# Query projection done in one sweep over the weight rows, with the prepared output-projection weight sums rescheduled and extended by one block

A Trainium2 kernel in Tile, reviewed for correctness before it was run.

## The reference

~~~python
import math
import jax, jax.numpy as jnp
from jax import lax
import numpy as np
D_MODEL = 2048
BATCH = 1
SEQ = 256
DEPTH = 1
CHUNK = 64
N_MIXERS = 2
EPS = 1e-6
GLA_HEADS = 4
GLA_KEY_WIDTH = D_MODEL // 2
GLA_VAL_WIDTH = D_MODEL
GLA_DK = GLA_KEY_WIDTH // GLA_HEADS
GLA_DV = GLA_VAL_WIDTH // GLA_HEADS
GLA_GATE_RANK = 16
GLA_GATE_TEMP = 16.0
GLA_IN_WIDTH = 2 * GLA_KEY_WIDTH + 2 * GLA_VAL_WIDTH + GLA_GATE_RANK
S5_WIDTH = D_MODEL // 2
S5_GROUP = 16
S5_GROUPS = S5_WIDTH // S5_GROUP
S5_STATE = 64
S5_DT_MIN = 1e-3
S5_DT_MAX = 1e-1
S5_EIG_CLIP = -1e-4
MLP_HIDDEN = 4 * D_MODEL
kernel_name = "hybrid_gla_s5_stream_block"
def _rmsnorm(x, g):
    xf = x.astype(jnp.float32)
    y = xf * lax.rsqrt(jnp.mean(xf * xf, axis=-1, keepdims=True) + EPS)
    return (y * g.astype(jnp.float32)).astype(x.dtype)
def _gla_mixer(h, w_in, w_gate_up, b_gate, o_norm, w_out):
    bsz, seq, _ = h.shape
    nc = seq // CHUNK
    proj = h @ w_in
    q, k, v, r, g_low = jnp.split(
        proj,
        [GLA_KEY_WIDTH, 2 * GLA_KEY_WIDTH, 2 * GLA_KEY_WIDTH + GLA_VAL_WIDTH,
         2 * GLA_KEY_WIDTH + 2 * GLA_VAL_WIDTH], axis=-1)
    log_a = jax.nn.log_sigmoid((g_low @ w_gate_up + b_gate).astype(jnp.float32)) / GLA_GATE_TEMP
    def to_chunks(t, dh):
        return t.reshape(bsz, nc, CHUNK, GLA_HEADS, dh).transpose(1, 0, 3, 2, 4).astype(jnp.float32)
    qc = to_chunks(q, GLA_DK) * (GLA_DK ** -0.5)
    kc = to_chunks(k, GLA_DK)
    vc = to_chunks(v, GLA_DV)
    ac = to_chunks(log_a, GLA_DK)
    cum = jnp.cumsum(ac, axis=3)
    total = cum[:, :, :, -1:, :]
    k_dec = kc * jnp.exp(total - cum)
    chunk_decay = jnp.exp(total[:, :, :, 0, :])
    def step(state, xs):
        q_c, k_c, v_c, d_c = xs
        state = d_c[..., None] * state + jnp.einsum('bhck,bhcv->bhkv', k_c, v_c)
        return state, jnp.einsum('bhck,bhkv->bhcv', q_c, state)
    s0 = jnp.zeros((bsz, GLA_HEADS, GLA_DK, GLA_DV), jnp.float32)
    _, o = lax.scan(step, s0, (qc, k_dec, vc, chunk_decay))
    o = o * lax.rsqrt(jnp.mean(o * o, axis=-1, keepdims=True) + EPS) * o_norm.astype(jnp.float32)
    o = o.transpose(1, 0, 3, 2, 4).reshape(bsz, seq, GLA_VAL_WIDTH).astype(h.dtype)
    return (o * jax.nn.silu(r)) @ w_out
def _s5_mixer(h, w_in, lam_re, lam_im, log_dt, b_re, b_im, c_re, c_im, d_skip, w_out):
    bsz, seq, _ = h.shape
    u = (h @ w_in).astype(jnp.float32)
    ug = u.reshape(bsz, seq, S5_GROUPS, S5_GROUP)
    lr = jnp.minimum(lam_re.astype(jnp.float32), S5_EIG_CLIP)
    li = lam_im.astype(jnp.float32)
    dt = jnp.exp(log_dt.astype(jnp.float32))[:, None]
    mag = jnp.exp(lr * dt)
    ang = li * dt
    ab_re = mag * jnp.cos(ang)
    ab_im = mag * jnp.sin(ang)
    den = lr * lr + li * li
    nr = ab_re - 1.0
    f_re = (nr * lr + ab_im * li) / den
    f_im = (ab_im * lr - nr * li) / den
    br = b_re.astype(jnp.float32)
    bi = b_im.astype(jnp.float32)
    bb_re = f_re[..., None] * br - f_im[..., None] * bi
    bb_im = f_re[..., None] * bi + f_im[..., None] * br
    bu_re = jnp.einsum('gnc,blgc->blgn', bb_re, ug)
    bu_im = jnp.einsum('gnc,blgc->blgn', bb_im, ug)
    a_re = jnp.broadcast_to(ab_re, bu_re.shape)
    a_im = jnp.broadcast_to(ab_im, bu_im.shape)
    def combine(e1, e2):
        a1r, a1i, b1r, b1i = e1
        a2r, a2i, b2r, b2i = e2
        return (a2r * a1r - a2i * a1i,
                a2r * a1i + a2i * a1r,
                a2r * b1r - a2i * b1i + b2r,
                a2r * b1i + a2i * b1r + b2i)
    _, _, x_re, x_im = lax.associative_scan(combine, (a_re, a_im, bu_re, bu_im), axis=1)
    y = (jnp.einsum('gcn,blgn->blgc', c_re.astype(jnp.float32), x_re)
         - jnp.einsum('gcn,blgn->blgc', c_im.astype(jnp.float32), x_im))
    y = y.reshape(bsz, seq, S5_WIDTH) + d_skip.astype(jnp.float32) * u
    y = jax.nn.gelu(y).astype(h.dtype)
    val, gate = jnp.split(y @ w_out, 2, axis=-1)
    return val * jax.nn.sigmoid(gate)
def _sq_relu_mlp(h, w_up, w_down):
    a = jax.nn.relu(h @ w_up)
    return (a * a) @ w_down
def setup_inputs(seed: int = 0) -> dict:
    key = jax.random.key(seed)
    ks = jax.random.split(key, 24)
    n_gla = len(range(0, DEPTH, N_MIXERS))
    n_s5 = len(range(1, DEPTH, N_MIXERS))
    res_scale = (2 * DEPTH) ** -0.5
    def nrm(k, shape, scale):
        return jax.random.normal(k, shape, jnp.float32) * scale
    def gain(k, shape):
        return 1.0 + 0.02 * jax.random.normal(k, shape, jnp.float32)
    lam_im0 = math.pi * jnp.arange(S5_STATE, dtype=jnp.float32)
    return {
        'x': jax.random.normal(ks[0], (BATCH, SEQ, D_MODEL), jnp.float32),
        'gla_norm': gain(ks[1], (n_gla, D_MODEL)),
        'gla_w_in': nrm(ks[2], (n_gla, D_MODEL, GLA_IN_WIDTH), D_MODEL ** -0.5),
        'gla_w_gate_up': nrm(ks[3], (n_gla, GLA_GATE_RANK, GLA_KEY_WIDTH), GLA_GATE_RANK ** -0.5),
        'gla_b_gate': 1.0 + 0.1 * jax.random.normal(ks[4], (n_gla, GLA_KEY_WIDTH), jnp.float32),
        'gla_o_norm': gain(ks[5], (n_gla, GLA_DV)),
        'gla_w_out': nrm(ks[6], (n_gla, GLA_VAL_WIDTH, D_MODEL), GLA_VAL_WIDTH ** -0.5 * res_scale),
        's5_norm': gain(ks[7], (n_s5, D_MODEL)),
        's5_w_in': nrm(ks[8], (n_s5, D_MODEL, S5_WIDTH), D_MODEL ** -0.5),
        's5_lam_re': -0.5 + 0.01 * jax.random.normal(ks[9], (n_s5, S5_GROUPS, S5_STATE), jnp.float32),
        's5_lam_im': lam_im0 + 0.01 * jax.random.normal(ks[10], (n_s5, S5_GROUPS, S5_STATE), jnp.float32),
        's5_log_dt': jax.random.uniform(ks[11], (n_s5, S5_GROUPS), jnp.float32,
                                        minval=math.log(S5_DT_MIN), maxval=math.log(S5_DT_MAX)),
        's5_b_re': nrm(ks[12], (n_s5, S5_GROUPS, S5_STATE, S5_GROUP), (2 * S5_GROUP) ** -0.5),
        's5_b_im': nrm(ks[13], (n_s5, S5_GROUPS, S5_STATE, S5_GROUP), (2 * S5_GROUP) ** -0.5),
        's5_c_re': nrm(ks[14], (n_s5, S5_GROUPS, S5_GROUP, S5_STATE), (2 * S5_STATE) ** -0.5),
        's5_c_im': nrm(ks[15], (n_s5, S5_GROUPS, S5_GROUP, S5_STATE), (2 * S5_STATE) ** -0.5),
        's5_d': jax.random.normal(ks[16], (n_s5, S5_WIDTH), jnp.float32),
        's5_w_out': nrm(ks[17], (n_s5, S5_WIDTH, 2 * D_MODEL), S5_WIDTH ** -0.5 * res_scale),
        'mlp_norm': gain(ks[18], (DEPTH, D_MODEL)),
        'mlp_w_up': nrm(ks[19], (DEPTH, D_MODEL, MLP_HIDDEN), D_MODEL ** -0.5),
        'mlp_w_down': nrm(ks[20], (DEPTH, MLP_HIDDEN, D_MODEL), MLP_HIDDEN ** -0.5 * res_scale),
        'final_norm': gain(ks[21], (D_MODEL,)),
    }
def reference(x, gla_norm, gla_w_in, gla_w_gate_up, gla_b_gate, gla_o_norm, gla_w_out,
              s5_norm, s5_w_in, s5_lam_re, s5_lam_im, s5_log_dt, s5_b_re, s5_b_im,
              s5_c_re, s5_c_im, s5_d, s5_w_out, mlp_norm, mlp_w_up, mlp_w_down, final_norm):
    h = x
    for i in range(DEPTH):
        j = i // N_MIXERS
        if i % N_MIXERS == 0:
            h = h + _gla_mixer(_rmsnorm(h, gla_norm[j]), gla_w_in[j], gla_w_gate_up[j],
                               gla_b_gate[j], gla_o_norm[j], gla_w_out[j])
        else:
            h = h + _s5_mixer(_rmsnorm(h, s5_norm[j]), s5_w_in[j], s5_lam_re[j], s5_lam_im[j],
                              s5_log_dt[j], s5_b_re[j], s5_b_im[j], s5_c_re[j], s5_c_im[j],
                              s5_d[j], s5_w_out[j])
        h = h + _sq_relu_mlp(_rmsnorm(h, mlp_norm[i]), mlp_w_up[i], mlp_w_down[i])
    return _rmsnorm(h, final_norm)
_drawn_inputs = setup_inputs
def setup_inputs(seed=0):
    import zlib
    import numpy as np
    out = dict(_drawn_inputs(seed))
    spreads = {}
    factors = {'gla_norm': 3.213,
     'gla_b_gate': 2.736,
     'gla_o_norm': 6.637,
     'mlp_norm': 12.239,
     'final_norm': 7.629}
    for name, (base, spread) in spreads.items():
        noise = np.random.default_rng([zlib.crc32(name.encode()), seed]).standard_normal(out[name].shape)
        drawn = base * np.exp(spread * noise) if base else spread * noise
        out[name] = __import__('jax').numpy.asarray(drawn.astype(out[name].dtype))
    for name, factor in factors.items():
        out[name] = (out[name] * factor).astype(out[name].dtype)
    return out
~~~

## The kernel before

This version passed the check below.

Parts that the change does not touch are left out, as marked.

~~~python
from collections import deque
from contextlib import ExitStack, contextmanager
import concourse.bass as bass
import concourse.tile as tile
from concourse import mybir
from concourse._compat import with_exitstack
from concourse.masks import make_identity
F32 = mybir.dt.float32
F32R = mybir.dt.float32r
AF = mybir.ActivationFunctionType
ALU = mybir.AluOpType
P = 128
T = 256
NT = T // P
X_FORMED = (0, 1, 4)
D = 2048
KT = D // P
HEADS = 4
DK = 256
DV = 512
KEYW = HEADS * DK
RANK = 16
CHUNK = 64
GATE_TEMP = 16.0
HID = 8192
EPS = 1e-6
G = 1024
GT = 512
WMAX = G + RANK
SLOT = 1088
WRAP = 16
ROW = 320
CUT = 12
OFF = 48
EVEN = (5, 6)
MR = 2 * GT
ROUNDS = HID // MR
WARM = 8
FINE = 3
@with_exitstack
def tile_gla_mlp(ctx, tc, x, xt, cols, w_vg, w_in, w_gate, w_out, w_up, w_down, final_norm, out):
    nc = tc.nc
    const = ctx.enter_context(tc.tile_pool(name="const", bufs=1))
    big = ctx.enter_context(tc.tile_pool(name="big", bufs=2))
    mid = ctx.enter_context(tc.tile_pool(name="mid", bufs=1))
    shared = ctx.enter_context(tc.tile_pool(name="shared", bufs=1))
    wpool = ctx.enter_context(tc.tile_pool(name="wpool", bufs=5))
    tmp = ctx.enter_context(tc.tile_pool(name="tmp", bufs=2))
    st = ctx.enter_context(tc.tile_pool(name="st", bufs=3))
    psum = ctx.enter_context(tc.tile_pool(name="psum", bufs=1, space=bass.MemoryType.PSUM))
    dram = ctx.enter_context(tc.tile_pool(name="dram", bufs=1, space=bass.MemoryType.DRAM))
    acc_free, aux_free = deque(range(6)), deque([6, 7])
    def psum_bank(i, name="acc"):
        return psum.tile([P, 512], F32, tag=f"b{i}", name=name)
    def acc_banks(n):
        acc_free.rotate(-n)
        return [psum_bank(acc_free[k - n]) for k in range(n)]
    def aux_bank():
        aux_free.rotate(-1)
        return psum_bank(aux_free[-1], "aux")
    side, jobs = deque(), deque()
    def pump(n=1):
        with tc.issue_after(last_hi[0].ins), tc.issue_after(last_lo[0].ins):
            for _ in range(n):
                if side:
                    side.popleft()()
            if jobs:
                jobs.popleft()()
    def flush():
        while side:
            side.popleft()()
    last_mm, newest, ordered = [None], [None], [False]
    last_load, last_hi, last_lo, last_sum, last_end = [None], [None], [None], [None], [None]
# ... lines 74 to 80 left out
    def slots():
        return [wpool.tile([P, SLOT], F32R, tag=i, name=i) for i in ("hi", "lo")]
# ... lines 83 to 92 left out
    def raw_tile():
        if n_raw[0] is not None:
            n_raw[0] += 1
            if n_raw[0] % 7 == 0:
                return wpool.tile([P, G], F32, tag="more", name="raw", bufs=1)
        return wpool.tile([P, WMAX], F32, tag="raw", name="raw", bufs=6)
    def weights(src, n, pieces=None, room=None, gap=None):
        to = room or slots()
        raw = raw_tile()
        loads, pieces = pieces or ([(0, n)], [(0, n)])
        for s in (slice(*p) for p in loads):
            dst = raw[:, s]
            if len(src.shape) == 3:
                dst = dst.rearrange("p (i c) -> p i c", i=2)
                with ExitStack() as order:
                    if n_raw[0] == 7:
                        order.enter_context(tc.issue_after(last_load[0].ins))
                    last_load[0] = nc.sync.dma_start(out=dst, in_=src)
                between = SLOT - OFF - 2 * GT if gap else 0
                to = [a[:, OFF - between : OFF + 2 * GT + between].rearrange("p (i c) -> p i c", i=2)[:, :, between:] for a in to]
                copy_hi(to[0], dst)
                with ExitStack() as order:
# ... lines 115 to 121 left out
    def halves(o, x, w, first, last):
        n = w.shape[-1]
        for c in range(0, n, T) if n % T == 0 else (0,):
            m = slice(c, c + T) if n % T == 0 else slice(0, n)
            newest[0] = nc.tensor.matmul(o[:, m], x, w[:, m], start=first and c == 0, stop=last, skip_group_check=True).ins
    def natural(row, source, n, cuts, pumps=1, ahead=None, order=range(KT)):
        acc = acc_banks(NT * len(cuts))
        acc = [acc[t * len(cuts) : (t + 1) * len(cuts)] for t in range(NT)]
        for step, kt in enumerate(order):
            wh, wl = weights(source(kt), n, ahead and ahead(kt))
            terms = lambda t: [(row(kt, t)[x], (wh, wl)[y]) for x, y in ((0, 0), (0, 1), (1, 0))]
            if ahead and step == 0:
                for c, (lo, hi) in enumerate(cuts):
                    for i in (0, 2, 1):
                        for t in range(NT):
                            s, w = terms(t)[i]
                            halves(acc[t][c], s, w[:, lo:hi], i == 0, False)
            else:
                odd = [c for c, (lo, hi) in enumerate(cuts) if (hi - lo) % T]
                for group in ([c for c in range(len(cuts)) if c not in odd], odd):
                    for t in range(NT):
                        for i, (s, w) in enumerate(terms(t)):
                            for c in group:
                                lo, hi = cuts[c]
                                halves(acc[t][c], s, w[:, lo:hi], step == 0 and i == 0, step == KT - 1 and i == 2)
            if step < KT - 1:
                pump(pumps)
        return acc
    def pair_of(w, kp, c0, even):
        return weights(w[2 * kp * P : 2 * (kp + 1) * P, c0 : c0 + GT].rearrange("(i p) c -> p i c", p=P), 2 * GT, gap=kp in even)
    def turned(row, w, c0, even=(0,), acc=None):
        acc = acc or acc_banks(GT // P // 2)
        for kp in range(KT // 2):
            wh, wl = pair_of(w, kp, c0, even)
            for i in range(2):
                kt = 2 * kp + i
                ah, al = row(kt)
                for j in range(GT // P):
                    s = slice(j * P, (j + 1) * P)
                    o = acc[j // 2][:, j % 2 * T : (j % 2 + 1) * T]
                    for n, (u, m) in enumerate(((wh, ah), (wh, al), (wl, ah))):
                        nc.tensor.matmul(
                            o, u[:, i, s], m, start=kt == 0 and n == 0 and j % 2 == 0,
                            stop=kt == KT - 1 and n == 2, skip_group_check=True,
                        )
                if kt < KT - 1:
                    pump()
        return acc
    def weight_sums(u):
        nc.vector.tensor_tensor(u[:, 2], u[:, 0], u[:, 2], op=ALU.subtract)
        return nc.vector.tensor_tensor(u[:, 1::2], u[:, 1::2], u[:, 2:3].to_broadcast([P, 2, T]), op=ALU.subtract)
    MADE_OUT = ((1, 1), (2, 1), (3, 1), (3, 6))
    MADE_DOWN = ()
    MADE_AT = ((2,), (4,), (2,), (10,))
    made = {}
    def make_sums(key, src):
        made[key] = dram.tile([2, P, G], F32, tag=f"made{len(made)}", name="made")
        raw, to = [], []
        def high():
            raw.append(raw_tile()[:, :G])
            with tc.issue_after(last_load[0].ins):
                last_load[0] = nc.sync.dma_start(out=raw[0].rearrange("p (i c) -> p i c", i=2), in_=src)
            u = raw[0].rearrange("p (f s) -> p f s", f=4)
            nc.vector.tensor_tensor(u[:, 0], u[:, 0], u[:, 1], op=ALU.add)
            weight_sums(u)
            to.extend(slots())
            nc.scalar.copy(to[0][:, :G], raw[0])
            nc.gpsimd.dma_start(out=made[key][0], in_=to[0][:, :G].bitcast(F32))
        def low():
            nc.vector.tensor_tensor(to[1][:, :G], raw[0], to[0][:, :G].bitcast(F32), op=ALU.subtract)
            nc.gpsimd.dma_start(out=made[key][1], in_=to[1][:, :G].bitcast(F32))
        return high, low
    def make_all():
        pair = lambda w, c0, g: w[c0 : c0 + 2 * P, g * GT : (g + 1) * GT].rearrange("(i p) c -> p i c", p=P)
        todo = [make_sums((None, g, kp), pair(w_out, 2 * kp * P, g)) for g, kp in MADE_OUT]
        todo += [make_sums((ROUNDS - 1, g, kp), pair(w_down, (ROUNDS - 1) * MR + 2 * kp * P, g)) for g, kp in MADE_DOWN]
        for places in MADE_AT:
            now = [lambda: None] * (KT - 1)
            for at in places:
                now[at], now[at + 1] = todo.pop(0)
# ... lines 202 to 217 left out
    def group(src_of, banks, sum_ids, order, summed, between, row, at_of, combine, put, filled=True, ready_of=lambda kp: None, rows_of={}):
# ... lines 219 to 223 left out
        def product(bank, o, a, w, n, last=False):
            for x in a[: 2 - n]:
                for d in range(0, w.shape[-1], T):
                    newest[0] = nc.tensor.matmul(
                        bank[:, o + d : o + d + T], x, w[:, d : d + T],
                        start=(not filled or bank in sums_banks) and bank.name not in begun, stop=last, skip_group_check=True,
                    ).ins
                    begun.add(bank.name)
# ... lines 232 to 236 left out
        for step, kp in enumerate(order):
# ... lines 238 to 241 left out
            if ready is not None:
                if not made_o:
                    made_o.extend(big.tile([P, 4 * G + 64], F32R, tag="C", name="pre")[:, : 4 * G].rearrange("p (b i c) -> b p i c", b=2, i=2))
# ... lines 245 to 255 left out
            else:
                last_load[0] = nc.sync.dma_start(out=raw.rearrange("p (i c) -> p i c", i=2), in_=src)
            w = parts(raw, 2 * GT, slots(), [(T * by, 2 * GT)])
            if by:
                if not sums_banks:
                    sums_banks.extend(psum_bank(i) for i in sum_ids)
                at = at_of(kp)
                p16, p57 = sums_banks
# ... lines 264 to 277 left out
            if by:
                def pending(u=raw, at=at, final=kp == [k for k in order if k in summed][-1], to=ready):
                    if not to:
                        to = slots()
                        for a in range(2):
                            copy_hi(*(x.rearrange("p (f s) -> p f s", f=4)[:, a::2] for x in (to[0][:, :G], u)))
# ... lines 284 to 292 left out
    HALF = [(0, 512), (512, 1024)]
    def even_at(a, b):
        order = [kt for kt in range(KT) if kt not in EVEN]
        order.insert(a, EVEN[0])
        order.insert(b, EVEN[1])
        return order
    def rows(w, c0, n=G, r0=0):
        return lambda kt: w[r0 + kt * P : r0 + (kt + 1) * P, c0 : c0 + n]
    colt = const.tile([P, 44], F32, name="colt")
    nc.scalar.dma_start(out=colt, in_=cols)
    g1 = lambda kt: colt[:, kt : kt + 1]
    g2 = lambda kt: colt[:, KT + kt : KT + kt + 1]
    go = lambda i: colt[:, 2 * KT + i : 2 * KT + i + 1]
    bg = lambda i: colt[:, 2 * KT + 4 + i : 2 * KT + 5 + i]
    ones = const.tile([P, P], F32, name="ones")
    nc.vector.memset(ones, 1.0)
    warm = aux_bank()
    for _ in range(WARM):
        nc.tensor.matmul(warm[:, :P], ones, ones, start=True, stop=True)
    one = const.tile([P, 1], F32, name="one")
    nc.scalar.copy(one, ones[:, :1])
    ident = const.tile([P, P], F32, name="ident")
    make_identity(nc, ident)
    mhalf = const.tile([P, 33], F32, name="mhalf")[:, :1]
    nc.gpsimd.memset(mhalf, -0.5)
    zz = big.tile([P, 2, 8, T], F32, tag="C", name="zz")
    kab = big.tile([P, 2, 8, T], F32, tag="C", name="kab")
    xs = [
        [
            big.tile([P, n * ROW + 64], F32R, tag=k + i, name="x" + k, bufs=1)[:, OFF : OFF + n * ROW].rearrange("p (k t) -> p k t", t=ROW)
            for i in "hl"
        ]
        for k, n in (("A", CUT), ("E", KT - CUT))
    ]
    def x_row(kt, lo, hi):
        return [a[:, kt - CUT * (kt >= CUT), lo:hi] for a in xs[kt >= CUT]]
    stream_x = lambda kt: x_row(kt, WRAP, WRAP + T)
    xe_gt = mid.tile([P, 4 * T], F32R, tag="ee", name="xe_gt")
    xe = xe_gt[:, : 2 * T].rearrange("p (i k s) -> p i k s", i=2, k=2)
# ... lines 332 to 337 left out
    def wrap_input(part, lo, hi):
        h, l = (a[:, lo:hi] for a in xs[part])
        nc.scalar.copy(h[:, :, T : T + WRAP], h[:, :, :WRAP].bitcast(F32))
        nc.vector.tensor_copy(l[:, :, T : T + WRAP], l[:, :, :WRAP].bitcast(F32))
    def from_bank(dst, bank):
        b = bank.rearrange("p (i t) -> p i t", i=2)
        nc.scalar.copy(dst[:, :, WRAP:T], b[:, :, : T - WRAP])
# ... lines 345 to 376 left out
    shared.tile([P, OFF], F32, tag="shift", name="shift")
    x_forms = {kp: shared.tile([P, G], F32R, tag=f"h{i}", name="xf").rearrange("p (i f s) -> p i f s", i=2, f=4) for i, kp in enumerate(X_FORMED)}
# ... lines 379 to 384 left out
    GR = 64 + RANK
    wgu = mid.tile([GR, KEYW], F32, tag="db", name="wgu")
    wgs = mid.tile([GR, KEYW + 64], F32R, tag="qt", name="wgs")[:, OFF : OFF + KEYW]
    r1 = const.tile([P, NT], F32, name="r1")
    r1k = const.tile([P, NT], F32, name="r1k")
    def clear_gate():
        nc.gpsimd.memset(wgu, 0.0)
        nc.gpsimd.memset(gn, 0.0)
    def load_x(t, half):
        c = slice(half * G, (half + 1) * G)
        with tc.issue_after(last_load[0].ins):
            nc.sync.dma_start(out=k_rows[:, t, c], in_=x[t * P : (t + 1) * P, c])
    def load_h(t, half):
        h[t, half] = shared.tile([P, G], F32, tag=f"h{2 * half + t}", name="h")
        with tc.issue_after(last_load[0].ins):
            nc.sync.dma_start(out=h.get((t, half)), in_=x[t * P : (t + 1) * P, half * G : (half + 1) * G])
    def load_gate():
        for p in (0, 32, 64):
# ... lines 403 to 405 left out
    ms1 = st.tile([P, NT], F32, name="ms1", bufs=1)
# ... lines 407 to 419 left out
    def make_x(kp):
        f = in_forms(wpool.tile([P, G], F32, tag="more", name="form", bufs=1))
# ... lines 422 to 428 left out
    x_jobs = [nothing] * 5 + [lambda kp=kp: make_x(kp) for kp in X_FORMED[:2]] + [nothing]
    side.extend([clear_gate] + x_jobs + [load_gate, lambda: (load_x(0, 0), make_x(X_FORMED[2])), lambda: load_x(0, 1)])
    side.extend([lambda: (load_x(1, 0), load_x(1, 1), split_gate())])
    side.extend([lambda: token_ssq(0), lambda: (token_ssq(1), token_rsqrt())])
    vh = big.tile([P, NT, D], F32R, tag="B", name="vh")
    vl = big.tile([P, NT, D], F32R, tag="B", name="vl")
    gn = tmp.tile([P, NT, GR], F32, tag="t512", name="gn", bufs=1)
    def put_v(bank, n, t, c0):
        nc.scalar.activation(vh[:, t, c0 : c0 + n], bank[:, :n], AF.Copy, scale=r1[:, t : t + 1])
        nc.vector.scalar_tensor_tensor(
            vl[:, t, c0 : c0 + n], bank[:, :n], r1[:, t : t + 1],
            vh[:, t, c0 : c0 + n].bitcast(F32), op0=ALU.mult, op1=ALU.subtract,
        )
    acc = natural(plain_x, rows(w_vg, 0, WMAX), WMAX, cuts, ahead=input_tile)
    flush()
    wrap_input(1, 0, KT - CUT)
    for t in range(NT):
        put_v(acc[t][0], 512, t, 0)
# ... lines 447 to 452 left out
    dq = const.tile([P, 8, 2], F32, name="dq")
# ... lines 454 to 457 left out
    def turn_gate():
        b = acc_banks(1)[0]
        for t in range(NT):
            nc.tensor.transpose(b[:GR, t * P : (t + 1) * P], gn[:, t, :], ident)
        nc.scalar.copy(gt, b[:GR, :T])
        m = slice(32, 32 + RANK)
        nc.vector.tensor_tensor(gt[m, :], b[m, :T], gt[m, :].bitcast(F32), op=ALU.subtract)
    def gate_logits(i):
        b = acc_banks(1)[0]
        for j in range(2):
            c = 2 * i + j
            nc.tensor.matmul(b[:, j * T : (j + 1) * T], wgs[:, c * P : (c + 1) * P], gt, start=True, stop=True)
        for j in range(2):
            c = 2 * i + j
# ... lines 472 to 493 left out
    def gate_spans_even():
        nonlocal db
        db = mid.tile([P, 8, 2, CHUNK], F32, tag="db", name="db")
# ... lines 497 to 510 left out
    for g in gate:
        side.extend([g, nothing])
    def decay_k(c):
        kc = kab[:, 0, c].rearrange("p (b s) -> p b s", b=4)
        kb = kab[:, 1, c, :P].rearrange("p (b s) -> p b s", b=2)
        nc.vector.tensor_tensor(kb, kc[:, 0::3], db[:, c], op=ALU.mult)
        nc.vector.tensor_tensor(kab[:, 0, c], kab[:, 0, c], zz[:, 1, c], op=ALU.mult)
    for half in range(2):
        acc = turned(stream_x, w_in, KEYW + half * GT, even=(0,) if half else (2, 3), acc=None if half else [aux_bank(), aux_bank()])
        for b in range(2):
            c0 = 4 * half + 2 * b
            from_bank(kab[:, 0, c0 : c0 + 2], acc[b])
    side.extend([lambda c=c: decay_k(c) for c in range(8)])
    QW = T + 3 * CHUNK
    qt = mid.tile([P, 8, QW], F32, tag="qt", name="qt")
    def extend_q(c):
        nc.scalar.copy(qt[:, c, T : T + CHUNK], qt[:, c, CHUNK:P])
        nc.vector.tensor_tensor(
            qt[:, c, T + CHUNK :].rearrange("p (b s) -> p b s", b=2),
            qt[:, c, P:T].rearrange("p (b s) -> p b s", b=2),
            dq[:, c, :].unsqueeze(2).to_broadcast([P, 2, CHUNK]),
            op=ALU.mult,
        )
    make = make_all()
    for half in range(2):
        jobs.extend(next(make))
        acc = turned(stream_x, w_in, half * GT, even=())
        for b in range(2):
            c0 = 4 * half + 2 * b
            from_bank(qt[:, c0 : c0 + 2], acc[b])
        side.extend([lambda c=c: extend_q(c) for c in range(4 * half, 4 * half + 4)])
    at = big.tile([P, 2, HEADS, 3 * P + 64], F32R, tag="C", name="at")
    ath, atl = ([at[:, i, hd, OFF : OFF + 3 * P] for hd in range(HEADS)] for i in range(2))
    def scores(hd, banks=None):
        ba, bb = banks or (aux_bank(), aux_bank())
        c0 = 2 * hd
        def mm(o, k, q):
            for c in range(2):
                newest[0] = nc.tensor.matmul(o, kab[:, k[0], c0 + c, k[1] : k[1] + P], q(qt[:, c0 + c]), start=c == 0, stop=c == 1).ins
        mm(bb[:, P:T], (1, 0), lambda q: q[:, :T].rearrange("p (b s) -> p b s", b=4)[:, 0::3])
        mm(ba[:, CHUNK:T], (0, 0), lambda q: q[:, T:])
        mm(bb[:, :P], (0, P), lambda q: q[:, P:T])
        a_h, a_l = ath[hd], atl[hd]
        first, last = slice(0, CHUNK), slice(CHUNK, P)
        for t, parts, b, src, dst, n in (
            (0, slice(0, P), ba, CHUNK, CHUNK, 3 * CHUNK),
            (0, first, bb, P, 0, CHUNK),
            (1, slice(0, P), bb, 0, T, CHUNK),
            (1, last, bb, T - CHUNK, T + CHUNK, CHUNK),
        ):
            o = slice(dst, dst + n)
            nc.scalar.activation(a_h[parts, o], b[parts, src : src + n], AF.Copy, scale=r1[parts, t : t + 1])
            nc.vector.scalar_tensor_tensor(
                a_l[parts, o], b[parts, src : src + n], r1[parts, t : t + 1], a_h[parts, o].bitcast(F32),
                op0=ALU.mult, op1=ALU.subtract,
# ... lines 566 to 569 left out
    comb_x = shared.tile([P, 4, T], F32, tag="h3", name="comb")
    shared.tile([P, 64 - OFF], F32, tag="shift_end", name="shift_end")
    ordered[0] = True
    newest[0] = None
    x_banks = [list(acc_free)[i : i + 2] for i in (0, 4)]
    x_sums = list(acc_free)[2:4]
    def two_scores(hd):
        spare = [psum_bank(i, "aux") for i in x_banks[1]]
        scores(hd)
        scores(hd + 1, spare)
    def x_group(n, c0, order, summed, between, put, rows_of={}):
        def combine(p16, p57):
            tt = nc.vector.tensor_tensor
# ... lines 583 to 591 left out
                nc.vector.tensor_tensor(o, two(banks[t]), o, op=ALU.add)
                put(o.rearrange("p f s -> p (f s)"), t)
        def at_of(kp):
            def at(k):
                if k < A12:
                    return [x_forms[kp][:, i, k] for i in range(2)]
                t, i = divmod((A11, A12, A21, A22).index(k), 2)
                return plain_x(2 * kp + i, t)
            return at
        def row(kt, t):
            return (row_x if (kt, t) in [(2 * kp + i, t) for kp in rows_of for t, i in rows_of[kp][:1]] else plain_x)(kt, t)
        group(
            lambda kp: w_in[2 * kp * P : 2 * (kp + 1) * P, c0 : c0 + GT], [psum_bank(i) for i in x_banks[n % 2]], x_sums,
            order, summed, between, row, at_of, combine, put_all, filled=False, rows_of=rows_of,
        )
    V0 = (5, 6, 2, 0, 4, 3, 1, 7), (0, 4, 1)
    V1 = (2, 5, 0, 3, 4, 6, 1, 7), (0, 4, 1)
    G0 = (2, 5, 0, 3, 4, 6, 1, 7), (0, 4, 1)
    G1 = (2, 0, 5, 4, 3, 1, 6, 7), (0, 4, 1)
    FIRST = {2: ((0, 1), (0, 0), (1, 0), (1, 1)), 3: ((0, 0), (0, 1), (1, 0), (1, 1))}
    now = next(make)
    rest = [side.popleft() for _ in range(len(side))]
    at_of_v = lambda c: lambda bank, t: put_v(bank, 512, t, G + c)
    between = {
        0: lambda: [f() for f in rest[0:2]], 2: lambda: [f() for f in rest[2:4]],
        1: lambda: two_scores(0), 4: lambda: two_scores(2),
    }
    x_group(0, 3 * KEYW, *V0, {i: lambda i=i: (between.get(i, nothing)(), now[i]()) for i in range(8)}, at_of_v(0), FIRST)
    x_group(1, 3 * KEYW + GT, *V1, {}, at_of_v(GT), {2: FIRST[2]})
    on = big.tile([P, NT, D], F32, tag="C", name="on")
    def attend(hd, t):
        o = aux_bank()
        blocks = [(0, 0)] if t == 0 else [(0, P), (1, T)]
        vs = slice(hd * DV, (hd + 1) * DV)
        n = 0
        for src, lo in blocks:
            a_h, a_l = (a[hd][:, lo : lo + P] for a in (ath, atl))
            for s, v in ((a_h, vh), (a_h, vl), (a_l, vh)):
                halves(o, s, v[:, src, vs], n == 0, n == 3 * len(blocks) - 1)
                n += 1
        ss = st.tile([P, 1], F32, tag="oss", name="oss")
        sq = tmp.tile([P, DV], F32, tag="t512", name="sq", bufs=1)
        nc.scalar.activation(sq, o, AF.Square, scale=r1k[:, t : t + 1], accum_out=ss)
        nc.vector.tensor_scalar(ss, ss, 1.0 / DV, EPS, op0=ALU.mult, op1=ALU.add)
        rs = st.tile([P, 1], F32, tag="ors", name="ors")
        rsqrt(rs, ss)
        nc.vector.tensor_scalar(on[:, t, vs], o, r1k[:, t : t + 1], rs, op0=ALU.mult, op1=ALU.mult)
    attends = [lambda hd=hd, t=t: attend(hd, t) for hd in range(HEADS) for t in range(NT)]
    def gate_x(c0):
        def put(s, t):
            nc.scalar.activation(s, s, AF.Silu, scale=r1[:, t : t + 1])
            nc.vector.tensor_tensor(on[:, t, c0 : c0 + GT], on[:, t, c0 : c0 + GT], s, op=ALU.mult)
        return put
    x_group(2, 4 * KEYW, *G0, {i + 1: f for i, f in enumerate(attends[:6])}, gate_x(0), {2: FIRST[2]})
    x_group(3, 4 * KEYW + GT, *G1, {i: f for i, f in enumerate(attends[6:])}, gate_x(GT))
    acc_free.clear()
    acc_free.extend(x_banks[0] + x_sums + x_banks[1])
    jobs.extend(next(make))
    oth = otl = None
    some = mid.tile([P, 7, 512], F32, tag="qt", name="some")
    def gate_out(acc, c0):
        for c in range(2):
            for t in range(NT):
                lo = c0 + 512 * c
                s = some[:, 2 * c + t]
                nc.scalar.activation(s, acc[t][c], AF.Silu, scale=r1[:, t : t + 1])
                nc.vector.tensor_tensor(on[:, t, lo : lo + 512], on[:, t, lo : lo + 512], s, op=ALU.mult)
    FORMED = (0, 1, 6, 7)
    raw_forms = [in_forms(some[:, 4:6].rearrange("p a b -> p (a b)")), in_forms(mid.tile([P, G], F32, tag="db", name="form"))]
# ... lines 661 to 668 left out
    def turn(src, row, gain, q, forms_of=None, banks=None):
        bs = banks or [aux_bank(), aux_bank()]
        for i in range(4):
            kt, b, o = 4 * q + i, bs[i // 2], i % 2 * T
            for t in range(NT):
                newest[0] = nc.tensor.matmul(
                    b[:, o + t * P : o + (t + 1) * P], src[:, t, kt * P : (kt + 1) * P], ident, is_transpose=True,
                    start=i % 2 == t == 0, stop=i % 2 == t == 1, skip_group_check=True,
                ).ins
        for kp in (2 * q, 2 * q + 1):
            if forms_of and kp in FORMED:
                turn_pair(kp, bs[kp - 2 * q], gain, forms_of(kp))
                continue
# ... lines 682 to 689 left out
    oth, otl = (big.tile([P, KT * T + 192], F32R, tag="B", name="ot" + i) for i in "hl")
    of_pairs = big.tile([P, 4 * G + 64], F32R, tag="C", name="of")[:, OFF:-16].rearrange("p (b i f s) -> p b i f s", b=2, i=2, f=8)
    BOTH = (4, 5)
    def forms_o(kp):
        if kp < 2:
            return [of_pairs[:, kp, i] for i in range(2)]
        c = (12 * T + OFF + 128, OFF)[kp - 6]
        return [in_forms(a[:, c : c + G]) for a in (oth, otl)]
    def place_o(kt):
        e = BOTH[0]
        if kt in BOTH:
            return e * T + 64 + (kt - e) * (T + 64), P + OFF
        return kt * T + (OFF if kt < e else OFF + 128), P
    def row_o(kt, t):
        if kt // 2 in FORMED:
            return [a[:, (A11, A21)[t] - kt % 2] for a in forms_o(kt // 2)]
        o, d = place_o(kt)
# ... lines 707 to 718 left out
    def spare_out(g):
        return [psum_bank(out_ids[2 * (1 - g % 2) + t], "aux") for t in range(NT)]
    side.extend([nothing] * 2 + [lambda: (
        turn(on, turned_o, gain_o, 0, forms_o),
        turn(on, turned_o, gain_o, 1, forms_o, [psum_bank(i, "aux") for i in r_banks[4:]]),
    )])
    side.extend([nothing] + [lambda i=i: load_h(i % 2, i // 2) for i in range(4)] + [nothing] * 2 + [lambda: begin_out(0)])
    r_banks = list(acc_free)
    out_ids = r_banks[4:] + r_banks[:4]
    acc = natural(once_x, rows(w_in, 5 * KEYW), G, HALF, order=even_at(3, 5))
    flush()
    gate_out(acc, G)
    hs = const.tile([P, NT, 4], F32, name="hs")
    GROUPS = D // GT
    comb = some[:, 0:3].rearrange("p a b -> p (a b)").rearrange("p (f s) -> p f s", f=6)
    def out_group(g, order, summed, between):
        def combine(p16, p57):
            tt = nc.vector.tensor_tensor
# ... lines 737 to 743 left out
            for t in range(NT):
                o = h[:, t, g * GT : (g + 1) * GT].rearrange("p (f s) -> p f s", f=2)
                nc.vector.tensor_tensor(o, two(banks[t]), comb[:, 4 * t : 4 * t + 2], op=ALU.add)
        def at_of(kp):
            f = forms_o(kp)
            return lambda k: [a[:, k] for a in f]
        group(
            lambda kp: w_out[2 * kp * P : 2 * (kp + 1) * P, g * GT : (g + 1) * GT], [out_banks[g, t] for t in range(NT)], out_ids[4:],
            order, summed, between, row_o, at_of, combine, put, ready_of=lambda kp: made.get((None, g, kp)),
        )
    def ssq_h(g):
        for t in range(NT):
            sq = tmp.tile([P, GT], F32, tag="t512", name="sq", bufs=1)
            nc.scalar.activation(sq, h[:, t, g * GT : (g + 1) * GT], AF.Square, accum_out=hs[:, t, g : g + 1])
    ORDER = (3, 0, 2, 1, 4, 7, 6, 5), (1, 3, 7, 2, 0, 6, 4, 5)
    newest[0] = None
    ordered[0] = True
    out_group(0, ORDER[0], FORMED, {
        1: lambda: (turn(on, turned_o, gain_o, 2), turn(on, turned_o, gain_o, 3, forms_o, spare_out(0))),
        3: lambda: begin_out(1),
    })
    hth, htl = (big.tile([P, KT, T], F32R, tag="A" + i, name="h" + i, bufs=1) for i in "hl")
    turned_h = lambda kt: [a[:, kt, :].rearrange("p (t s) -> p t s", t=NT) for a in (hth, htl)]
    for g in range(1, GROUPS):
        out_group(g, ORDER[1], FORMED if g == 3 else (0, 1, 7), {
            2: lambda: turn(h, turned_h, g2, g - 1), 4: lambda: ssq_h(g - 1),
            **({3: lambda: begin_out(g + 1)} if g + 1 < GROUPS else {}),
        })
    sums = [big.tile([P, 4, T], F32, tag="E" + i, name="sums", bufs=1) for i in "hl"]
    sums += [mid.tile([P, 4, T], F32, tag=i, name="sums") for i in ("db", "ee")]
    r2 = const.tile([P, NT], F32, name="r2")
    def scale2():
        ssq_h(GROUPS - 1)
        ms2 = st.tile([P, NT], F32, name="ms2")
        nc.vector.reduce_sum(ms2, hs, axis=mybir.AxisListType.X)
        nc.vector.tensor_scalar(ms2, ms2, 1.0 / D, EPS, op0=ALU.mult, op1=ALU.add)
        for t in range(NT):
            rsqrt(r2[:, t : t + 1], ms2[:, t : t + 1])
    def scale2_diagonals():
        for t in range(NT):
            nc.vector.tensor_scalar(free_work[:, t * P : (t + 1) * P], ident, r2[:, t : t + 1], None, op0=ALU.mult)
    def last_turn():
        b = psum_bank(others[-1], "row")
        with then_mm():
            for t in range(NT):
                c = slice(t * P, (t + 1) * P)
                newest[0] = nc.tensor.matmul(b[:, c], ones, free_work[:, c], start=True, stop=True).ins
        with then_mm():
            turn(h, turned_h, g2, 3)
        nc.scalar.copy(r2row, b[:, :T])
    side.extend([nothing] * 3 + [scale2, nothing, scale2_diagonals] + [nothing] * 2 + [last_turn])
    KP = MR // P // 2
    work = mid.tile([P, 2 * G + T], F32, tag="qt", name="work")
# ... lines 797 to 804 left out
    LEAD = KT + 2
    UPS = ROUNDS * MR // GT * KT // 2
    firsts, others = list(acc_free)[:2], list(acc_free)[2:]
    free = deque([*firsts, *aux_free, *others])
    def matmul(o, x, w, first, last):
        newest[0] = nc.tensor.matmul(o, x, w, start=first, stop=last, skip_group_check=True).ins
    def up():
        ended = deque()
# ... lines 813 to 819 left out
        for m in range(ROUNDS):
            for q in range(MR // GT):
                taken = [free.popleft() for _ in range(2)]
                acc = [psum_bank(i, "up") for i in taken]
                even = ((4,), (0,))[q] if m == 0 else (6,) if (m, q) in ((ROUNDS // 2 - 1, 0), (ROUNDS - 1, 1)) else ()
                for kp in range(KT // 2):
                    yield from up_step(acc, m * MR + q * GT, kp, even)
                    n_steps[0] += 1
                    piece()
                    yield
                if m == 0:
                    flush()
                ended.extend(ends(m, q, acc, taken))
        while ended:
            yield
            piece()
            yield
    def up_step(acc, c0, kp, even):
        w = pair_of(w_up, kp, c0, even)
        def products(i, n):
            for j in range(GT // P):
                k = 1 - j % 2
                o = acc[j // 2][:, k * T : (k + 1) * T]
                for a in ((hth, htl), (hth,))[n]:
                    matmul(
                        o, w[n][:, i, j * P : (j + 1) * P], a[:, 2 * kp + i],
                        kp == i == n == 0 and a is hth and j % 2 == 0, kp == KT // 2 - 1 and n == 1,
                    )
        for i in range(2):
            with then_mm():
                products(i, 0)
            if 2 * kp + i < KT - 1:
                pump()
        yield
        with then_mm():
            for i in (1, 0) if kp in even else (0, 1):
                products(i, 1)
    newest_form = [None, None]
# ... lines 858 to 861 left out
    def ends(m, q, acc, taken):
        act = big.tile([P, 4 * G + 64], F32R, tag="BC"[q], name="act")[:, OFF:-16]
        acts[m][q] = act = act.rearrange("p (b i f s) -> p b i f s", b=2, i=2, f=8)
        normal = []
        def start():
            normal.extend(normalized(acc[b], free_work[:, b * 2 * T : (b + 1) * 2 * T]) for b in range(2))
            free.extend(taken)
        make = lambda b: forms(m, 2 * q + b, normal[b])
        split = lambda b: form_parts(m, 2 * q + b, act[:, b])
        if m == ROUNDS - 1 and q == MR // GT - 1:
            return [lambda: (start(), make(0)), lambda: split(0), lambda: make(1), lambda: split(1)]
        if q == 0:
            return [start, lambda: make(0), lambda: split(0), lambda: make(1), lambda: split(1)]
        return [start, lambda: make(0), lambda: (split(0), make(1)), lambda: split(1)]
    def normalized(bank, s):
        s = s.rearrange("p (i t) -> p i t", i=2)
# ... lines 878 to 884 left out
    def forms(m, kp, s):
# ... lines 886 to 888 left out
        ))
        if True in ways_of(m, kp):
            form_sums(f, lambda o, x, y, op: on_vector(nc.vector.tensor_tensor(o, x, y, op=op)))
    def form_parts(m, kp, act):
        ways = ways_of(m, kp)
        some = slice(0 if True in ways else A12, 8 if False in ways else A21)
        x = form[:, some].rearrange("p f s -> p (f s)")
        oh, ol = (act[:, i, some].rearrange("p f s -> p (f s)") for i in range(2))
# ... lines 897 to 1072 left out
    fb = mid.tile([P, D], F32, tag="qt", name="fb")
    nc.scalar.dma_start(out=fb, in_=final_norm.unsqueeze(0).to_broadcast([P, D]))
    hf = big.tile([P, NT, D], F32, tag="Ah", name="hf", bufs=1)
    fs = const.tile([P, NT, 6], F32, name="fs")
    n_fs = [0] * NT
    def square(t, src):
        n = src.shape[-1]
        sq = tmp.tile([P, 512], F32, tag="t512", name="sqf", bufs=1)
# ... lines 1081 to 1089 left out
    KL = MR // P
    LAST, ROOM = 6, 2
    room = big.tile([P, 2, ROOM, G], F32R, tag="Al", name="room", bufs=1)
# ... lines 1093 to 1121 left out
    for t in range(NT):
        for c, (lo, hi) in enumerate(cuts[t]):
# ... lines 1124 to 1130 left out
            some = st.tile([P, 1], F32, tag="some", name="some")
# ... lines 1132 to 1134 left out
            sf = st.tile([P, 1], F32, tag="sf", name="sf")
# ... lines 1136 to 1138 left out
        rf = st.tile([P, 1], F32, tag="rf", name="rf")
# ... lines 1140 to 1147 left out
def kernel(**inputs):
# ... lines 1149 to 1173 left out
    for name, a in given.items():
        a = _np.ascontiguousarray(a)
        arrays[f"in_{name}"] = a
        args.append(nc.dram_tensor(f"in_{name}", a.shape, _mybir.dt.from_np(a.dtype), kind="ExternalInput").ap())
    args.append(nc.dram_tensor("out_0", (T, D), _mybir.dt.float32, kind="ExternalOutput").ap())
# ... lines 1179 to 1183 left out
~~~

## The change

The query projection ran as two column halves, each streaming pairs of weight tiles into two PSUM banks. It becomes one sweep over the sixteen 128-row tiles, each loaded as a full 1024-column row block and accumulated into four banks. Three weight-sum preparations for the output projection now ride on that sweep instead of two. The added one, `(2, 6)`, lets output group 2 use the seven-product form on pair 6 as group 3 already does. The query extensions are deferred to the first value group, just ahead of the scores that read them.

~~~diff
--- before.py
+++ after.py
@@ -169,11 +169,11 @@
         return acc
     def weight_sums(u):
         nc.vector.tensor_tensor(u[:, 2], u[:, 0], u[:, 2], op=ALU.subtract)
         return nc.vector.tensor_tensor(u[:, 1::2], u[:, 1::2], u[:, 2:3].to_broadcast([P, 2, T]), op=ALU.subtract)
-    MADE_OUT = ((1, 1), (2, 1), (3, 1), (3, 6))
+    MADE_OUT = ((1, 1), (2, 1), (2, 6), (3, 1), (3, 6))
     MADE_DOWN = ()
-    MADE_AT = ((2,), (4,), (2,), (10,))
+    MADE_AT = ((1, 6, 11), (2,), (10,))
     made = {}
     def make_sums(key, src):
         made[key] = dram.tile([2, P, G], F32, tag=f"made{len(made)}", name="made")
         raw, to = [], []
@@ -531,15 +531,25 @@
             dq[:, c, :].unsqueeze(2).to_broadcast([P, 2, CHUNK]),
             op=ALU.mult,
         )
     make = make_all()
-    for half in range(2):
-        jobs.extend(next(make))
-        acc = turned(stream_x, w_in, half * GT, even=())
-        for b in range(2):
-            c0 = 4 * half + 2 * b
-            from_bank(qt[:, c0 : c0 + 2], acc[b])
-        side.extend([lambda c=c: extend_q(c) for c in range(4 * half, 4 * half + 4)])
+    jobs.extend(next(make))
+    acc = acc_banks(4)
+    for kt in range(KT):
+        wh, wl = weights(rows(w_in, 0)(kt), G, room=[a[:, OFF : OFF + G] for a in slots()])
+        xh, xl = stream_x(kt)
+        for j in range(8):
+            o = acc[j // 2][:, j % 2 * T : (j % 2 + 1) * T]
+            for n, (u, m) in enumerate(((wh, xh), (wh, xl), (wl, xh))):
+                nc.tensor.matmul(
+                    o, u[:, j * P : (j + 1) * P], m, start=kt == 0 and n == 0 and j % 2 == 0,
+                    stop=kt == KT - 1 and n == 2, skip_group_check=True,
+                )
+        if kt < KT - 1:
+            pump(2)
+    for b in range(4):
+        from_bank(qt[:, 2 * b : 2 * b + 2], acc[b])
+    side.extend([lambda c=c: extend_q(c) for c in range(8)])
     at = big.tile([P, 2, HEADS, 3 * P + 64], F32R, tag="C", name="at")
     ath, atl = ([at[:, i, hd, OFF : OFF + 3 * P] for hd in range(HEADS)] for i in range(2))
     def scores(hd, banks=None):
         ba, bb = banks or (aux_bank(), aux_bank())
@@ -612,9 +622,9 @@
     now = next(make)
     rest = [side.popleft() for _ in range(len(side))]
     at_of_v = lambda c: lambda bank, t: put_v(bank, 512, t, G + c)
     between = {
-        0: lambda: [f() for f in rest[0:2]], 2: lambda: [f() for f in rest[2:4]],
+        0: lambda: [f() for f in rest[0:4]], 2: lambda: [f() for f in rest[4:8]],
         1: lambda: two_scores(0), 4: lambda: two_scores(2),
     }
     x_group(0, 3 * KEYW, *V0, {i: lambda i=i: (between.get(i, nothing)(), now[i]()) for i in range(8)}, at_of_v(0), FIRST)
     x_group(1, 3 * KEYW + GT, *V1, {}, at_of_v(GT), {2: FIRST[2]})
@@ -764,9 +774,9 @@
     })
     hth, htl = (big.tile([P, KT, T], F32R, tag="A" + i, name="h" + i, bufs=1) for i in "hl")
     turned_h = lambda kt: [a[:, kt, :].rearrange("p (t s) -> p t s", t=NT) for a in (hth, htl)]
     for g in range(1, GROUPS):
-        out_group(g, ORDER[1], FORMED if g == 3 else (0, 1, 7), {
+        out_group(g, ORDER[1], FORMED if g > 1 else (0, 1, 7), {
             2: lambda: turn(h, turned_h, g2, g - 1), 4: lambda: ssq_h(g - 1),
             **({3: lambda: begin_out(g + 1)} if g + 1 < GROUPS else {}),
         })
     sums = [big.tile([P, 4, T], F32, tag="E" + i, name="sums", bufs=1) for i in "hl"]
~~~

## The check

The check is the build for the chip, then a run in the instruction-level simulator with its race detector on. The run must end, and the outputs must be finite and agree with the reference within bounds. The ways it can end:

A. it passes
B. a data race: two accesses to the same memory (SBUF, PSUM or DRAM) that nothing orders, a PSUM bank conflict among them
C. a semaphore race: a wait that different increments can meet, or an increment or clear that is not ordered with a wait and can change what the wait sees
D. deadlock or hang: instructions wait on each other for ever, whether the build finds the cycle, the simulator stops, or the run times out
E. NaN or inf turns up in an output or on the way
F. wrong values: finite, but they differ from the reference by more than the check allows
G. a read of memory that was never written or still holds another tile's data, or an access out of bounds
H. the build refuses the kernel: no space, an operand or instruction that the hardware rules do not allow, or a check of the builder such as low-precision accumulation
I. the chip stops the program with an error

## The review, before the run

**Least trusted place: the side and job queues.** They are plain deques, so a wrong count would silently drop work.
- `pump(2)` runs 15 times (`kt < KT - 1`). That is 30 side pops and 15 job pops.
- `now` has `KT - 1 = 15` entries, so every job runs. The places 1, 6 and 11 fill 1–2, 6–7 and 11–12 without overlap.
- With L gate entries left over, the old code popped 30 of L + 12 and needed exactly four to remain at the end. The new code pops 30 of L + 8, so the decays finish whenever the old version worked.
- The eight `extend_q` entries are appended after the sweep, so `rest` has eight. Slices `rest[0:4]` and `rest[4:8]` use them all.
- `two_scores(0)` reads `qt` 0–3 and `two_scores(2)` reads 4–7. Step 0 precedes step 1, and step 2 precedes step 4. If the keys were pair numbers, V0's order (5, 6, 2, 0, 4, 3, 1, 7) would still put 2 before 4 and 0 before 1.

**Generator.** `make_all` yields once per entry of `MADE_AT`, now three. There are three `next(make)` calls: the sweep, the first value group, and the final gate projection. The places total 3 + 1 + 1 = 5, matching the five `MADE_OUT` entries. Place 2 lies within `range(8)`, and place 10 within the 15 pumps of `natural`.

**PSUM banks.** `acc_banks(4)` takes the same four banks as two calls of `acc_banks(2)` and leaves the same rotation. `x_banks` and `x_sums` are therefore unchanged. The visible bank users among the gate jobs, `turn_gate` and `gate_logits`, draw from the same rotation; `decay_k` and the make jobs use no PSUM. All four banks are drained by `from_bank` before the value groups take them again, and those reads depend only on earlier matmuls.

**Accumulation bits.** Each bank holds two 256-column outputs. `start=kt == 0 and n == 0 and j % 2 == 0` clears the bank once. The odd `j` then finds clear bits and overwrites, which agrees with the zero-region rule on the Trainium skill's PSUM page. `turned` uses the same scheme.

**Indices.** `rows(w_in, 0)(kt)` is 128 rows by columns 0–1023, exactly the query columns. Bank b holds column tiles 2b and 2b+1 and goes to `qt[:, 2 * b : 2 * b + 2]`. `stream_x` still supplies wrapped tokens, which `from_bank` unwraps. Per output, the order over `kt` and `n` is unchanged, so the query values should be too.

**Weight tiles.** `OFF + G = 48 + 1024 = 1072` is below `SLOT = 1088`. Raw loads need 1024 columns and fit even the `more` tile of `[P, G]`. The omitted two-dimensional branch of `weights` must honour `room`. The later `room` tile has rows of width G, which suggests that use already exists.

**Slots.** A made block now holds its raw and hi tiles across one `weights` call, because `low` comes a pump later. That is two live tiles against 6 raw and 5 hi buffers. The value group and `natural` already straddle steps this way. The sweep makes 19 raw tiles where there were 18.

**Output group 2.** `FORMED if g > 1` adds pair 6, and `made` holds `(None, 2, 6)`. Group 3 already used two prepared blocks, and `pre` has `b=2`. Group 3 uses the same `pre` tile as group 2, and group 2's products do not depend on group 3's loads. Final pair 6 falls at step 5; group 0 already ends its sums at step 6 before group 1 begins. DRAM writes and later reads go through pool tiles, so Tile orders them.

**Numerics.** One more pair uses the hi/lo seven-product form already used in groups 0 and 3, so the added error is small.

**Names.** The new function-level loop variables (`u`, `m`, `n`, `o`, `j` among them) clash with no closure shown.

Chances: A 0.90, B 0.01, C 0.005, D 0.03, E 0.005, F 0.02, G 0.01, H 0.015, I 0.005.

Forecast: A.

## The result

The version passed the check.

## An earlier try

An earlier version of this change read memory that it had not written, or went out of bounds:

~~~text
RuntimeError: Attempt to read data for sbuf tensor qt_1277 (id: 129) accessed memory that's potentially conflicting with
  - wgs_115 (line 387, id: 22)
~~~

From that version to this one:

~~~diff
--- before.py
+++ after.py
@@ -539,19 +539,19 @@
         xh, xl = stream_x(kt)
         for j in range(8):
             o = acc[j // 2][:, j % 2 * T : (j % 2 + 1) * T]
             for n, (u, m) in enumerate(((wh, xh), (wh, xl), (wl, xh))):
                 nc.tensor.matmul(
                     o, u[:, j * P : (j + 1) * P], m, start=kt == 0 and n == 0 and j % 2 == 0,
                     stop=kt == KT - 1 and n == 2, skip_group_check=True,
                 )
         if kt < KT - 1:
-            pump()
+            pump(2)
     for b in range(4):
         from_bank(qt[:, 2 * b : 2 * b + 2], acc[b])
     side.extend([lambda c=c: extend_q(c) for c in range(8)])
     at = big.tile([P, 2, HEADS, 3 * P + 64], F32R, tag="C", name="at")
     ath, atl = ([at[:, i, hd, OFF : OFF + 3 * P] for hd in range(HEADS)] for i in range(2))
     def scores(hd, banks=None):
         ba, bb = banks or (aux_bank(), aux_bank())
         c0 = 2 * hd
         def mm(o, k, q):
~~~

## Which parts matter

Each of these was run through the same check:

- the change without its part at lines 173 to 175 (from `MADE_OUT = ((1, 1), (2, 1), (3, 1), (3, 6))`) of the kernel before: produced NaN or inf ("NonfiniteError: made_1281 has 131072 nan elements, 100%")
- the change without its part at lines 535 to 541 (from `for half in range(2):`) of the kernel before: was refused by the build ("StopIteration:  /   line 1180, in kernel: tile_gla_mlp(tc, *args) /   line 649, in tile_gla_mlp: jobs.extend(next(make))")
- the change without its part at lines 616 to 616 (from `0: lambda: [f() for f in rest[0:2]], 2: lambda: [f() for f in rest[2:4`) of the kernel before: read memory that it had not written, or went out of bounds ("RuntimeError: Attempt to read data for sbuf tensor qt_1277 (id: 129) accessed memory that's uninitialized")

## Why

**Side queue.** `pump(2)` decides whether the deferred work is emitted. The new sweep pumps at `kt` 0 to 14, so it can take up to 30 side entries, and it takes 15 jobs.

Call the gate entries still queued at its start L. Eight `decay_k` entries follow them, and the eight `extend_q` entries are appended only after the sweep. The old loop could also take up to 30, from L + 12 entries, and its `rest` slices used only four. So L is at most 18, and the new sweep empties L + 8.

The earlier try differed only in `pump()`. It took 15, so L − 7 older entries stood ahead of the extensions in `rest`. The slices reach eight places, so the last extensions were never called, and early ones came too late or not at all.

Its error names `wgs`, which shares tag `"qt"` with `qt`. `wgs` is `KEYW + 64` = 1088 columns wide. The extensions of `qt` tiles 0 and 1 lie at columns 256–447 and 704–895, inside that width. So the failing read is most likely head 0's `q[:, T:]`. That puts L at 10 or more; the exact value is not shown.

**The `rest` slices.** With them left out, `rest[0:2]` and `rest[2:4]` run extensions 0 to 3, and 4 to 7 never run. Taking the keys as steps, step 1 calls `two_scores(0)`, which reads tiles 0 to 3, before step 2 extends 2 and 3. Tile 2's extension starts at column 1152, past `wgs`, which fits "accessed memory that's uninitialized". In the passing version `rest[0:4]` precedes `two_scores(0)` and `rest[4:8]` precedes `two_scores(2)`.

The `wgs` message of the earlier try also favours steps. Under pair numbers `two_scores(2)` would come first and read columns past `wgs`.

**The generator.** `MADE_AT = ((1, 6, 11), (2,), (10,))` yields three times, for three `next(make)` calls. Keeping the old two-half loop makes four calls, and the build stops with `StopIteration` at the last.

Keeping the old `MADE_OUT` and `MADE_AT` gives four yields for three calls. The fourth entry, `(3, 6)`, is then declared in `made` but its jobs never run. The reported 131072 NaN elements are `P * G`, one half of a `made` tile. The three places 1, 6 and 11 fill 1–2, 6–7 and 11–12 of the 15 job pops.

**PSUM.** Each of four banks holds two 256-column sums, and `start=kt == 0 and n == 0 and j % 2 == 0` clears each bank once. Dropping `j % 2 == 0` would clear the even half's bits, and its first matmul at `kt` 1 would overwrite the sum (not run). The PSUM page of the Trainium skill describes that loss.

`acc_banks(4)` holds four of six banks throughout. `turn_gate` and `gate_logits` draw from the same rotation, and a third such draw inside the sweep would name a live bank. The first key half runs on the two aux banks, which leaves all six free for early gate jobs. The list `gate` is left out above, so the pass is the evidence that no such draw did harm in the sweep.

**Not settled.** No run isolates `FORMED if g > 1`. The two-dimensional branch of `weights` and the reading of `made` inside `group` are left out above.

## On a chip

The prepared sums are written by gpsimd DMAs and loaded again later; the Trainium skill's DMA page says that only a completion semaphore orders such a pair, so a chip run rests on the waits that Tile generates. Nothing shown tells how close the float32r hi/lo products come to the reference on silicon, or whether the single sweep is faster.

## The review in hindsight

The forecast was right, and the deciding step was the queue count: "That is 30 side pops and 15 job pops", then the comparison of L + 12 with L + 8. Its remark that "a wrong count would silently drop work" is what the earlier try with one pop per pump shows. The generator count of three yields for three calls is confirmed by the two runs that broke it.

One step was thin. "`acc_banks(4)` takes the same four banks as two calls of `acc_banks(2)`" settles the rotation afterwards. It names the same four banks only if no gate job drew a bank during the old first half, and it does not say how long the banks are held. The old loop held two accumulators at a time; the new one holds four of six for the whole sweep, while gate jobs may draw single banks. The review named `turn_gate` and `gate_logits` and did not count how many could still be queued. The visible `acc=None if half else [aux_bank(), aux_bank()]` in the key loop would have helped, since it keeps the acc banks free while the early gate jobs run.

## What to carry to other kernels

When a loop that drains a work queue is merged or shortened, recount the pops against everything queued before it and every fixed slice taken after it; here half the pops left a buffer's extension unwritten when it was read. Count the yields of a generator of jobs against its `next` calls: one call too many stopped the build, and one too few left a declared DRAM tile unwritten. A table of prepared work and the code that consumes it have to change together.
